# A change to a kernel

A Trainium2 kernel in Tile. Each change is traced through the code before it is run; then its result is given, and at the end why.

## The inputs

From the reference program:

~~~python
D_MODEL = 1024
BATCH = 1
SEQ = 1024
DEPTH = 1
ROPE_THETA = 10000.0
EPS = 1e-6
Q_BLOCK = 128
MLA_HEADS = 4
MLA_Q_RANK = 256
MLA_KV_RANK = 256
MLA_NOPE_DIM = 128
MLA_ROPE_DIM = 64
MLA_V_DIM = 128
DIFF_HEADS = 4
DIFF_QK_DIM = 64
DIFF_V_DIM = 2 * DIFF_QK_DIM
MIX_WIDTH = MLA_HEADS * MLA_V_DIM + DIFF_HEADS * DIFF_V_DIM
IN_SPLITS = (MLA_Q_RANK, MLA_KV_RANK, MLA_ROPE_DIM,
             DIFF_HEADS * 2 * DIFF_QK_DIM, DIFF_HEADS * 2 * DIFF_QK_DIM, DIFF_HEADS * DIFF_V_DIM)
IN_COLS = sum(IN_SPLITS)
N_GROUPS = 4
EXPERTS_PER_GROUP = 8
N_EXPERTS = N_GROUPS * EXPERTS_PER_GROUP
TOP_K = 2
D_EXPERT = 512
MOE_BLOCK = 128
kernel_name = 'hymba_mla_diffattn_hiermoe_encoder'
_drawn_inputs = setup_inputs
def setup_inputs(seed: int = 0) -> dict:
    key = jax.random.key(seed)
    ks = jax.random.split(key, 32)
    f32 = jnp.float32
    L, D = DEPTH, D_MODEL
    def nrm(k, shape, std):
        return jax.random.normal(k, shape, f32) * std
    def gain(k, shape):
        return 1.0 + 0.02 * jax.random.normal(k, shape, f32)
    return {
        'x': nrm(ks[0], (BATCH, SEQ, D), 1.0),
        'c': nrm(ks[1], (BATCH, D), 1.0),
        'w_ada': nrm(ks[2], (L, D, 6 * D), 0.5 * D ** -0.5),
        'b_ada': nrm(ks[3], (L, 6 * D), 0.02),
        'norm1_g': gain(ks[4], (L, D)),
        'w_in': nrm(ks[5], (L, D, IN_COLS), D ** -0.5),
        'q_a_norm_g': gain(ks[6], (L, MLA_Q_RANK)),
        'w_q_up': nrm(ks[7], (L, MLA_Q_RANK, MLA_HEADS * (MLA_NOPE_DIM + MLA_ROPE_DIM)), MLA_Q_RANK ** -0.5),
        'kv_a_norm_g': gain(ks[8], (L, MLA_KV_RANK)),
        'w_kv_up': nrm(ks[9], (L, MLA_KV_RANK, MLA_HEADS * (MLA_NOPE_DIM + MLA_V_DIM)), MLA_KV_RANK ** -0.5),
        'lambda_q1': nrm(ks[10], (L, DIFF_QK_DIM), 0.1),
        'lambda_k1': nrm(ks[11], (L, DIFF_QK_DIM), 0.1),
        'lambda_q2': nrm(ks[12], (L, DIFF_QK_DIM), 0.1),
        'lambda_k2': nrm(ks[13], (L, DIFF_QK_DIM), 0.1),
        'subln_g': gain(ks[14], (L, DIFF_V_DIM)),
        'w_out': nrm(ks[15], (L, MIX_WIDTH, D), MIX_WIDTH ** -0.5),
        'norm2_g': gain(ks[16], (L, D)),
        'w_router_group': nrm(ks[17], (L, D, N_GROUPS), D ** -0.5),
        'b_router_group': nrm(ks[18], (L, N_GROUPS), 0.01),
        'w_router_expert': nrm(ks[19], (L, D, N_EXPERTS), D ** -0.5),
        'b_router_expert': nrm(ks[20], (L, N_EXPERTS), 0.01),
        'w_expert_gate': nrm(ks[21], (L, N_EXPERTS, D, D_EXPERT), D ** -0.5),
        'w_expert_up': nrm(ks[22], (L, N_EXPERTS, D, D_EXPERT), D ** -0.5),
        'w_expert_down': nrm(ks[23], (L, N_EXPERTS, D_EXPERT, D), D_EXPERT ** -0.5),
        'final_norm_g': gain(ks[24], (D,)),
    }
def setup_inputs(seed=0):
    import zlib
    import numpy as np
    out = dict(_drawn_inputs(seed))
    spreads = {}
    factors = {'b_ada': 2.739,
     'norm1_g': 8.0,
     'q_a_norm_g': 8.0,
     'w_q_up': 3.156,
     'kv_a_norm_g': 8.0,
     'lambda_q1': 8.0,
     'lambda_k1': 3.045,
     'lambda_q2': 190.736,
     'lambda_k2': 3.296,
     'subln_g': 8.0,
     'norm2_g': 4.854,
     'b_router_group': 8.0,
     'b_router_expert': 8.0,
     'final_norm_g': 24.636}
    for name, (base, spread) in spreads.items():
        noise = np.random.default_rng([zlib.crc32(name.encode()), seed]).standard_normal(out[name].shape)
        drawn = base * np.exp(spread * noise) if base else spread * noise
        out[name] = __import__('jax').numpy.asarray(drawn.astype(out[name].dtype))
    for name, factor in factors.items():
        out[name] = (out[name] * factor).astype(out[name].dtype)
    return out
~~~

## The kernel

This version passes the check below. Parts that the changes do not touch are left out, as marked.

~~~python
import math
from contextlib import ExitStack
import concourse.bass as bass
import concourse.tile as tile
from concourse import mybir
from concourse.masks import make_identity
from concourse._compat import with_exitstack
F32 = mybir.dt.float32
F32R = mybir.dt.float32r
BF16 = mybir.dt.bfloat16
I32 = mybir.dt.int32
AF = mybir.ActivationFunctionType
ALU = mybir.AluOpType
AX = mybir.AxisListType
PSUM = bass.MemoryType.PSUM
DRAM = bass.MemoryType.DRAM
EPS = 1e-6
D = 1024
S = 1024
NT = 8
NE = 32
DE = 512
C = 96
# ... lines 24 to 29 stand in the diff
T0, T1, T2, T3, TN = 0, 0, 1, 2, 3
SP0, SP1, GU0, NW, NX0 = 2, 3, 13, 14, 4
NX = 2
WL, K0, KS = 7, 80, 4
LAM0 = 0.8 - 0.6 * math.exp(0.0)
@with_exitstack
def tile_hymba(
    ctx, tc, x, c, w_ada, b_ada, norm1_g, w_in, q_a_norm_g, w_q_up, kv_a_norm_g, w_kv_up,
    lambda_q1, lambda_k1, lambda_q2, lambda_k2, subln_g, w_out, norm2_g,
    w_router_group, b_router_group, w_router_expert, b_router_expert,
    w_expert_gate, w_expert_up, w_expert_down, final_norm_g, cos_t, sin_t, out, dbg=None, stop=9,
):
    nc = tc.nc
    V, A, G, T, Y = nc.vector, nc.scalar, nc.gpsimd, nc.tensor, nc.sync
    dbg = dbg or {}
    def f32(ap):
        return ap.bitcast(F32)
    def bcast_rows(src, n, cols):
        return bass.AP(tensor=src.tensor, offset=src.offset, ap=[[0, n], [1, cols]])
    def mm3(ps, ahi, alo, bhi, blo, first, last):
        T.matmul(ps, ahi, bhi, start=first, stop=False)
        T.matmul(ps, ahi, blo, start=False, stop=False)
        T.matmul(ps, alo, bhi, start=False, stop=last)
    consts = ctx.enter_context(tc.tile_pool(name="consts", bufs=1, side="right"))
    dram = ctx.enter_context(tc.tile_pool(name="dram", bufs=1, space=DRAM))
    ident = consts.tile([128, 128], F32, name="ident")
    make_identity(nc, ident)
    ones = consts.tile([128, 128], F32, name="ones")
    V.memset(ones, 1.0)
    epsc = consts.tile([128, 1], F32, name="epsc")
    V.memset(epsc, EPS)
    colsb = consts.tile([128, 72], F32, name="colsb")
# ... lines 62 to 68 left out
    ada_d = dram.tile([1, 6 * D], F32, name="ada_d")
    qk_d = dram.tile([4, 5, 128, S], F32R, name="qk_d")
# ... lines 71 to 74 left out
    h2_d = dram.tile([S, D], F32, name="h2_d")
    x2_d = dram.tile([S, D], F32, name="x2_d")
# ... lines 77 to 81 left out
    xr = x[0].rearrange("(t p) d -> p t d", p=128)
    wi = w_in[0].rearrange("(k p) n -> p k n", p=128)
    RT = dict(reuse_waits="tile")
    cTs, hTs, s1 = ExitStack(), ExitStack(), ExitStack()
    ps1 = s1.enter_context(tc.tile_pool(name="s1ps", bufs=1, space=PSUM, **RT))
# ... lines 87 to 94 left out
    def store(dst, src):
        Y.dma_start(f32(dst), f32(src))
    def w_tiles():
        return (wp.tile([128, 4, 512], F32, name="wraw", tag="wraw", bufs=2),
                wp.tile([128, 4, 512], F32R, name="whi", tag="whi"),
                wp.tile([128, 4, 512], F32R, name="wlo", tag="wlo"))
    def split_w(tiles, src, ks, width):
        raw, hi, lo = (w[:, ks, :width] for w in tiles)
        Y.dma_start(raw, src)
        A.copy(hi, raw)
        V.tensor_sub(lo, raw, f32(hi))
    wa = w_ada[0].rearrange("(p k) n -> p k n", k=8)
    def ada_load(pool, n, bufs):
        w = pool.tile([128, 8, 256], F32, name="adaw", tag="adaw", bufs=bufs)
        Y.dma_start(w, wa[:, :, n * 256:(n + 1) * 256])
        return w
    def ada_sum(pool, w, eng, bufs=4):
        acc = pool.tile([128, 256], F32, name="adaacc", tag="adaacc", bufs=bufs)
        if eng is V:
            V.tensor_scalar(acc, w[:, 0], sc[:, 0:1], None, op0=ALU.mult)
            for k in range(1, 8):
                V.scalar_tensor_tensor(acc, w[:, k], sc[:, k:k + 1], acc, op0=ALU.mult, op1=ALU.add)
        else:
            for k in range(8):
                A.activation(w[:, k], w[:, k], AF.Copy, scale=sc[:, k:k + 1])
            G.tensor_add(w[:, 0:4], w[:, 0:4], w[:, 4:8])
            G.tensor_add(w[:, 0:2], w[:, 0:2], w[:, 2:4])
            G.tensor_add(acc, w[:, 0], w[:, 1])
        return acc
    def in_proj(t, width, w, ps, ds=range(8)):
        for d in ds:
            hi, lo = w[d // 4][1:]
# ... lines 127 to 143 stand in the diff
            V.tensor_mul(t2[:, :, h], ps[:, :, 1 - h],
                         sinb[:, t, h][:, None, :].to_broadcast([128, m, 32]))
        ov = o.rearrange("p m c (h d) -> p m c h d", h=2)
        V.tensor_add(ov[:, :, 0], t1, t2)
        A.copy(ov[:, :, 1], ov[:, :, 0])
    def flip(tiles):
        ptr = ps1.tile([128, 512], F32, name="ptr", tag="tr", bufs=2)
        for i, tl in enumerate(tiles):
            T.transpose(ptr[:, i * 128:(i + 1) * 128], tl, ident)
        return ptr
    def split_q(hi, lo, src, src_lo, hi_lo, scale):
        A.activation(hi, src, AF.Copy, scale=scale)
        V.scalar_tensor_tensor(lo, src_lo, scale, f32(hi_lo), op0=ALU.mult, op1=ALU.subtract)
    def split_v(pool, pz, dst, t):
        vs = pool.tile([128, 2, 512], F32R, name="vs", tag="vs", bufs=2)
        A.copy(vs[:, 0], pz)
        V.tensor_sub(vs[:, 1], pz, f32(vs[:, 0]))
        for l in range(2):
            Y.dma_start(f32(dst[:, :, t, l].rearrange("h p d -> p h d")),
                        f32(vs[:, l].rearrange("p (h d) -> p h d", h=4)))
    def zps():
# ... lines 165 to 170 stand in the diff
        Y.dma_start(cc, c[0].rearrange("(p k) -> p k", k=8))
        A.activation(sc, cc, AF.Silu)
        rows = sr.tile([72, 128], F32, name="rows")
        V.memset(rows, 0.0)
        Y.dma_start(rows[0:48], b_ada[0].rearrange("(k p) -> k p", p=128))
        Y.dma_start(rows[48:56], norm1_g[0].rearrange("(k p) -> k p", p=128))
        Y.dma_start(rows[56:58], q_a_norm_g[0].rearrange("(k p) -> k p", p=128))
        Y.dma_start(rows[58:60], kv_a_norm_g[0].rearrange("(k p) -> k p", p=128))
        Y.dma_start(rows[60:61], subln_g)
        pcol = mps()
        T.transpose(pcol[:, 0:72], rows, ident[:72, :72])
# ... lines 182 to 188 stand in the diff
            A.activation(hThi[:, 6:8, 512:], xt.rearrange("p (a b) -> p a b", a=2), AF.Square, accum_out=st[:, 0:1])
            A.activation(st[:, 1:2], st[:, 0:1], AF.Sqrt, bias=epsc, scale=1.0 / D)
            V.reciprocal(st[:, 2:3], st[:, 1:2])
            if on_act:
                A.activation(xt, xt, AF.Copy, scale=st[:, 2:3])
            else:
                V.tensor_scalar(xt, xt, st[:, 2:3], None, op0=ALU.mult)
        def flip_x(xs, j, half):
            hs = slice(half * 512, half * 512 + 512)
            ptr = flip([xt[:, j * 128:(j + 1) * 128] for xt in xs])
            hf = sa.tile([128, 512], F32, name="hf", tag="hf", bufs=2)
            A.activation(hThi[:, j, hs], ptr, AF.Identity, bias=b1[:, j:j + 1], scale=a1[:, j:j + 1])
            V.tensor_scalar(hf, ptr, a1[:, j:j + 1], b1[:, j:j + 1], op0=ALU.mult, op1=ALU.add)
            V.tensor_sub(hTlo[:, j, hs], hf, f32(hThi[:, j, hs]))
        wq0 = [w_tiles() for _ in range(2)]
        zs = [zps() for t in range(4)]
        adas = [ada_load(sa, 0, 3), ada_load(sa, 4, 3)]
        xs = [load_x(t) for t in range(4)]
        for xt in xs:
            norm_x(xt, False)
        xs2 = []
        t8 = sr.tile([128, 8], F32, name="t8")
        for i in range(4):
            qs = slice(2 * i, 2 * i + 2)
            if i:
                adas = [ada_load(sa, i, 3), ada_load(sa, 4 + i, 3)]
            split_w(wq0[i // 2], wi[:, 2 * i:2 * i + 2, 576:1088], slice(2 * (i % 2), 2 * (i % 2) + 2), 512)
            pab = mps()
            for s, w in enumerate(adas):
                if i == 0 and s == 0:
                    for j in range(2):
                        for k in range(8):
                            T.matmul(pab[:, j:j + 1], w[:, k, j * 128:(j + 1) * 128], sc[:, k:k + 1],
                                     start=k == 0, stop=k == 7)
                    continue
                acc = ada_sum(sa, w, V if s else G, 2)
                for j in range(2):
                    T.matmul(pab[:, 2 * s + j:2 * s + j + 1], acc[:, j * 128:(j + 1) * 128], ones[:, 0:1],
                             start=True, stop=True)
            V.tensor_add(b1[:, qs], pab[:, 0:2], colsb[:, qs])
            V.tensor_add(t8[:, qs], pab[:, 2:4], colsb[:, 8 + 2 * i:10 + 2 * i])
            V.scalar_tensor_tensor(a1[:, qs], t8[:, qs], 1.0, colsb[:, 48 + 2 * i:50 + 2 * i],
                                   op0=ALU.add, op1=ALU.mult)
            for j in range(2 * i, 2 * i + 2):
                flip_x(xs, j, 0)
            for t in range(4):
                in_proj(t, 512, wq0, zs[t], range(2 * i, 2 * i + 2))
            xs2.append(load_x(4 + i))
            norm_x(xs2[i], True)
# ... lines 238 to 245 stand in the diff
        lw = sr.tile([1, 2, 64], F32, name="lw")
        ls = sr.tile([1, 4], F32, name="ls")
        V.tensor_mul(lw, lr[:, 0::2], lr[:, 1::2])
        V.reduce_sum(ls[:, 0:2], lw, axis=AX.X)
        A.activation(ls[:, 2:4], ls[:, 0:2], AF.Exp)
        V.tensor_scalar(ls[:, 0:1], ls[:, 2:3], -1.0, -LAM0, op0=ALU.mult, op1=ALU.add)
        V.tensor_add(ls[:, 1:2], ls[:, 0:1], ls[:, 3:4])
        plam = mps()
        T.matmul(plam[:, 0:1], ones[0:1, :], ls[:, 1:2], start=True, stop=True)
# ... lines 255 to 315 stand in the diff
    Y.dma_start(wr[:, :, 4:36], w_router_expert[0].rearrange("(k p) n -> p k n", p=128))
    Y.dma_start(brt[:, 0:4], b_router_group.to_broadcast([128, 4]))
    Y.dma_start(brt[:, 4:36], b_router_expert.to_broadcast([128, 32]))
    iot = consts.tile([128, 48], F32, name="iot")
    G.iota(iot[:, 0:32], pattern=[[1, 32]], base=0, channel_multiplier=0, allow_small_or_imprecise_dtypes=True)
    G.iota(iot[:, 32:36], pattern=[[-1, 4]], base=4, channel_multiplier=0, allow_small_or_imprecise_dtypes=True)
    G.iota(iot[:, 36:44], pattern=[[-1, 8]], base=8, channel_multiplier=0, allow_small_or_imprecise_dtypes=True)
    i32, d4, d8 = iot[:, 0:32], iot[:, 32:36], iot[:, 36:44]
    lowt = consts.tile([128, 128], BF16, name="lowt")
    onesb = consts.tile([128, 128], BF16, name="onesb")
    G.memset(onesb, 1.0)
    G.memset(lowt, 1.0)
    G.affine_select(lowt, lowt, pattern=[[1, 128]], compare_op=ALU.is_gt, fill=0.0, base=0, channel_multiplier=-1)
    with tc.tile_pool(name="s1c", bufs=2, **RT) as sb:
        w = in_w(1600, 512)
        for t in range(NT):
            if t == 4:
                in_w(0, 256)
# ... lines 334 to 341 stand in the diff
    cTlo = cTp.tile([128, 4, S], F32R, name="cTlo")
    def load_up(wt, n):
        raw, hi, lo = (w.rearrange("p k n -> p (k n)")[:, :2 * n].rearrange("p (k n) -> p k n", k=2) for w in w_tiles())
        Y.dma_start(raw, wt[0].rearrange("(k p) n -> p k n", p=128))
        A.copy(hi, raw)
        V.tensor_sub(lo, raw, f32(hi))
        return hi, lo
    with tc.tile_pool(name="s1d", bufs=2, **RT) as sb:
        for g in range(2):
            width = 320 if g else 256
            w = in_w(256 * g, width)
            for half in range(2):
                if half:
                    if g:
                        up_w = [load_up(w_q_up, 768), load_up(w_kv_up, 1024)]
                    else:
                        in_w(256, 320)
                cns, rps = [], []
                hs = slice(half * 512, half * 512 + 512)
                for t in range(4 * half, 4 * half + 4):
                    pz = zps()
                    in_proj(t, width, w, pz[:, :width])
                    cn = sb.tile([128, 256], F32, name="cn", tag="cn", bufs=6)
                    junk = sb.tile([128, 256], F32, name="junk2", tag="junk2", bufs=1)
                    st = sb.tile([128, 4], F32, name="st2", tag="st2", bufs=4)
                    A.activation(junk, pz[:, :256], AF.Square, accum_out=st[:, 0:1])
                    A.activation(st[:, 1:2], st[:, 0:1], AF.Sqrt, bias=epsc, scale=1.0 / 256)
                    V.reciprocal(st[:, 2:3], st[:, 1:2])
                    V.tensor_scalar(cn, pz[:, :256], st[:, 2:3], None, op0=ALU.mult)
                    cns.append(cn)
                    if g:
                        rp = sb.tile([128, 1, 2, 64], F32, name="rpk", tag="rpk", bufs=5)
                        rope(sb, pz[:, 256:320].rearrange("p (m h d) -> p m h d", m=1, h=2), 1, t, rp)
                        rps.append(rp)
                for j in range(2):
                    jj = 2 * g + j
                    ptr = flip([cn[:, j * 128:j * 128 + 128] for cn in cns])
                    gcol = colsb[:, 56 + jj:57 + jj]
                    A.activation(cThi[:, jj, hs], ptr, AF.Copy, scale=gcol)
                    V.scalar_tensor_tensor(cTlo[:, jj, hs], ptr, gcol, f32(cThi[:, jj, hs]),
                                           op0=ALU.mult, op1=ALU.subtract)
                if g:
                    ptr = flip([rp[:, 0].rearrange("p c d -> p (c d)") for rp in rps])
                    A.copy(K1pe[:, hs], ptr)
                    V.tensor_sub(KLpe[:, hs], ptr[0:64], f32(K1pe[0:64, hs]))
# ... lines 387 to 393 left out
    def load_head(kind, h, part):
        if h >= 4:
            return
        src, v = (mq_d, vm_d) if kind == "m" else (qk_d, vd_d)
# ... lines 398 to 410 left out
    with tc.tile_pool(name="s1e", bufs=2, **RT) as sb:
        load_head("d", 0, 0)
        load_head("d", 0, 1)
        heads["m", 0] = [[tile_a() for _ in range(5)], None]
        def to_m(h, i, hs):
            if h == 0:
                return heads["m", 0][0][i][:, hs], lambda: None
            st = sb.tile([128, 512], F32R, name="stg", tag="stg", bufs=6)
            return st, lambda: store(mq_d[h, i, :, hs], st)
        for h in range(4):
            for src, (whi, wlo), base in ((0, qw, h * 192), (2, kw, h * 256)):
                for half in range(2):
                    hs = slice(half * 512, half * 512 + 512)
                    pz = zps()
                    for r in range(2):
                        mm3(pz, whi[:, r, base:base + 128], wlo[:, r, base:base + 128],
                            cThi[:, src + r, hs], cTlo[:, src + r, hs], r == 0, r == 1)
                    (sh, put_h), (sl, put_l) = to_m(h, src, hs), to_m(h, src + 1, hs)
                    if src == 0:
                        split_q(sh, sl, pz, pz, sh, MSC)
                    else:
                        A.copy(sh, pz)
                        V.tensor_sub(sl, pz, f32(sh))
# ... lines 434 to 437 left out
        for half in range(2):
            hs = slice(half * 512, half * 512 + 512)
            rps = []
            for t in range(4 * half, 4 * half + 4):
                ts = slice(t * 128, t * 128 + 128)
                pz = zps()
                for r in range(2):
                    mm3(pz[:, :256], cThi[:, r, ts], cTlo[:, r, ts], qv[0][:, r], qv[1][:, r], r == 0, r == 1)
                rp = sb.tile([128, 4, 2, 64], F32, name="rpq", tag="rpq", bufs=6)
                rope(sb, pz[:, :256].rearrange("p (m h d) -> p m h d", m=4, h=2), 4, t, rp)
                rps.append(rp)
                pz = zps()
                for r in range(2):
                    mm3(pz, cThi[:, 2 + r, ts], cTlo[:, 2 + r, ts], kv[0][:, r], kv[1][:, r], r == 0, r == 1)
                split_v(sb, pz, vm_d, t)
            for h in range(4):
                ptr = flip([rp[:, h].rearrange("p c d -> p (c d)") for rp in rps])
                st, put = to_m(h, 4, hs)
                split_q(st, st[64:128], ptr, ptr[64:128], st[64:128], MSC)
# ... lines 457 to 460 left out
    if stop <= 1:
        if "qk" in dbg:
            Y.dma_start(dbg["qk"], f32(qk_d))
# ... lines 464 to 466 left out
            Y.dma_start(dbg["ada"][:, 2048:], ada_d[:, 2048:])
            Y.dma_start(dbg["k1"], f32(K1pe))
            Y.dma_start(dbg["kl"], f32(KLpe))
# ... lines 470 to 472 left out
    ps2 = s2.enter_context(tc.tile_pool(name="s2ps", bufs=2, space=PSUM, **RT))
# ... lines 474 to 480 left out
    def scores(ps, parts, n):
        ns = slice(512 * n, 512 * n + 512)
        for i, (l, r) in enumerate(parts):
            T.matmul(ps[:, ns], l, r[:, ns], start=i == 0, stop=i == len(parts) - 1)
# ... lines 485 to 490 left out
    V.tensor_scalar(subg, colsb[:, 60:61], (1.0 - LAM0) * DOWN, None, op0=ALU.mult)
    mhalf = consts.tile([128, 4], F32, name="mhalf")
    V.memset(mhalf, -0.5)
    def neg_max(ps):
        mx = sm.tile([128, 1], F32, name="mx", tag="mx", bufs=6)
        V.reduce_max(mx, ps, axis=AX.X, negate=True)
        return mx
    def expo(ps, nb, z):
        e = ep.tile([128, S], F32, name="e", tag="e")
        A.activation(e, ps, AF.Exp, bias=nb, scale=1.0, accum_out=z)
        return e
    def flip_pt(e, pt, qi, b):
        ptr = ps2.tile([128, 512], F32, name="ptr2", tag="tr")
        for i in range(4):
            T.transpose(ptr[:, i * 128:(i + 1) * 128], e[:, (4 * b + i) * 128:(4 * b + i + 1) * 128], ident)
        q = slice(qi * 128, qi * 128 + 128)
        src = ptr.rearrange("p (k q) -> p k q", k=4)
        hi, lo = pt[b]
        A.copy(hi[:, :, q], src)
        return lambda: V.tensor_sub(lo[:, :, q], src, f32(hi[:, :, q]))
    work, outs = [], []
    def pv(n):
        for _ in range(min(n, len(work))):
            f, k = work.pop(0)
            f(k)
    def queue_pv(vt, pt, done):
        box = []
        def step(k):
            if k == 0:
                box.append(ps2.tile([128, 512], F32, name="po", tag="pv"))
# ... lines 521 to 523 left out
            if k == 7:
                outs.append(done(po))
        work.extend((step, k) for k in range(8))
    def put_mix(po, h, cch):
        kept = h == KEPT and cch == 0
        o = (vp if kept else sm).tile([128, 2, 512], F32R, name="om", tag="om", bufs=2 - kept)
        if kept:
            own.append(o)
        A.copy(o[:, 0], po)
# ... lines 533 to 540 left out
    def diff_out(po, h, cch):
        yield 0
        ysb = sm.tile([128, 512], F32, name="ysb", tag="ysb", bufs=1)
        A.copy(ysb, po)
        sq = sm.tile([128, 512], F32, name="sq", tag="sq", bufs=1)
        A.activation(sq, po, AF.Square, scale=DOWN)
        V.tensor_scalar(sq, sq, 1e36, None, op0=ALU.min)
        yield 0
        pss = ps2.tile([128, 512], F32, name="pss", tag="tr")
        for i in range(4):
            T.matmul(pss[:, i:i + 1], sq[:, i * 128:(i + 1) * 128], ones[:, 0:1], start=True, stop=True)
        r = sm.tile([128, 5, 4], F32, name="r", tag="r")
        V.tensor_scalar(r[:, 0], pss[:, 0:4], 1.0 / 128, EPS * DOWN * DOWN, op0=ALU.mult, op1=ALU.add)
        V.tensor_scalar(r[:, 1], r[:, 0], 2.0 ** 41, None, op0=ALU.is_lt)
        yield 1
        G.tensor_tensor(r[:, 2], r[:, 0], mhalf, op=ALU.pow)
# ... lines 557 to 559 left out
        V.tensor_scalar(r[:, 3], r[:, 3], -0.5, 1.5, op0=ALU.mult, op1=ALU.add)
# ... lines 561 to 564 left out
        for i in range(4):
            T.transpose(prb[:, i * 128:(i + 1) * 128], r[:, 4, i:i + 1].to_broadcast([128, 128]), ident)
        A.copy(sq, prb)
        V.scalar_tensor_tensor(ysb, ysb, subg, sq, op0=ALU.mult, op1=ALU.mult)
# ... lines 569 to 571 left out
    def hook(place):
        if place == 0:
            active.extend([g, next(g)] for g in outs)
            outs.clear()
        for a in list(active):
            if a[1] == place:
                a[1] = next(a[0], None)
                if a[1] is None:
                    active.remove(a)
    pts = {}
    def pt_of(kind, u):
        if u % 4 == 0:
            pts[kind] = [[tile_b(F32R, 4, 512) for _ in range(2)] for _ in range(2)]
# ... lines 585 to 598 left out
    def load_wo(n):
        for k in range(len(wo_raw), len(wo_raw) + n):
            wo_raw.append(tile_a(F32))
            Y.dma_start(wo_raw[k], wo[:, k])
    def split_wo():
        hi, lo = (tile_b(F32R, 2, 1024) for _ in range(2))
        for i in range(2):
            raw = wo_raw[2 * len(WO) + i]
            A.copy(hi[:, i], raw)
            V.tensor_sub(lo[:, i], raw, f32(hi[:, i]))
        WO.append((hi, lo))
    em = ed = half_d = None
    for n in range(32 + OFF + 1):
        u, n = n, n - OFF
        is_m, is_d = 0 <= n < 32, u < 32
        if is_m:
            h, qt = divmod(n, 8)
            qs = slice(qt * 128, qt * 128 + 128)
# ... lines 617 to 623 left out
        if half_d:
# ... lines 625 to 627 left out
            G.tensor_scalar(e2, e2, zd[:, 3:4], 1.0, op0=ALU.mult, op1=ALU.mult)
            for b in range(2):
                bs = slice(512 * b, 512 * b + 512)
                G.tensor_add(e1[:, bs], e1[:, bs], e2[:, bs])
# ... lines 632 to 641 left out
        if em is not None:
# ... lines 643 to 646 left out
        if em is not None:
            lo()
        pv(P1)
        if is_d:
            h, qt = divmod(u, 8)
            qs = slice(qt * 128, qt * 128 + 128)
            tl = heads["d", h][0]
            zd = sm.tile([128, 4], F32, name="zd", tag="zd", bufs=6)
            ps = s_tile()
            for b in range(2):
                scores(ps, [(tl[0][:, qs], tl[2]), (tl[0][0:64, qs], tl[4][0:64])], b)
            nb = neg_max(ps)
        if is_m:
            V.reciprocal(zm[:, 1:2], zm[:, 0:1])
            G.tensor_scalar(em2, em2, zm[:, 1:2], 1.0, op0=ALU.mult, op1=ALU.mult)
        if em is not None:
# ... lines 663 to 666 left out
        if ed is not None:
            pt = pt_of("d", u - 1)
            lo = flip_pt(ed, pt, (u - 1) % 4, 0)
        if is_d:
            e1 = expo(ps, nb, zd[:, 0:1])
        if ed is not None:
            lo()
        if is_d:
            ps = s_tile()
            for b in range(2):
                scores(ps, [(tl[1][:, qs], tl[3]), (tl[1][64:128, qs], tl[4][64:128])], b)
# ... lines 678 to 682 left out
            nb = neg_max(ps)
            V.reciprocal(zd[:, 2:3], zd[:, 0:1])
            G.tensor_scalar(e1, e1, zd[:, 2:3], 1.0, op0=ALU.mult, op1=ALU.mult)
        if ed is not None:
            lo = flip_pt(ed, pt, (u - 1) % 4, 1)
        if is_d:
            half_d = (e1, expo(ps, nb, zd[:, 1:2]), zd)
        if ed is not None:
            chunk_done("d", u - 1)
        pv(2)
        if ed is not None:
# ... lines 694 to 705 left out
    mixt, pms, xt3, x2s, sts, h2s, hTs3 = ({} for _ in range(7))
    def load_x(t):
        xt3[t] = tile_a(F32)
        Y.dma_start(xt3[t], xr[:, t])
    def load_mix(t):
        mixt[t] = vp.tile([128, NT, 2, 128], F32R, name="vt", tag="vt")
        if t < 4:
            for ks in (slice(0, KEPT), slice(KEPT + 1, 8)):
# ... lines 714 to 716 left out
    def out_proj(t, ks, n):
        if (t, n) not in pms:
            pms[t, n] = pmp.tile([128, 512], F32, name="pm", tag="pm")
        ns = slice(n * 512, n * 512 + 512)
# ... lines 721 to 731 left out
    while work or outs or active:
        for place in range(3):
            hook(place)
# ... lines 735 to 739 left out
        if turn == T2:
            load_x(0)
# ... lines 742 to 761 left out
    G.iota(tok, pattern=[[128, NT]], base=-BIG, channel_multiplier=1, allow_small_or_imprecise_dtypes=True)
    halves = xbp.tile([128, 2 * NT, 2], F32, name="halves")
    G.iota(halves[:, :, 0].rearrange("p (t k) -> p t k", k=2), pattern=[[1, NT], [0, 2]], base=-64,
           channel_multiplier=0, allow_small_or_imprecise_dtypes=True)
    G.iota(halves[:, :, 1], pattern=[[0, 2 * NT]], base=0, channel_multiplier=1, allow_small_or_imprecise_dtypes=True)
    iot_s = xbp.tile([128, C], F32, name="iot_s")
    G.iota(iot_s, pattern=[[1, C]], base=0, channel_multiplier=0, allow_small_or_imprecise_dtypes=True)
    xbufs = []
    def x_buf(pool):
        xbufs.append(pool.tile([C, D], F32, name="xb%d" % len(xbufs)))
        G.memset(xbufs[-1], 0.0)
    def gather(xb, gi):
        G.indirect_dma_start(out=xb, out_offset=None, in_=h2_d,
                             in_offset=bass.IndirectOffsetOnAxis(ap=gi, axis=0),
                             bounds_check=S - 1, oob_is_err=False)
    ps3 = s3.enter_context(tc.tile_pool(name="s3ps", bufs=2, space=PSUM, **RT))
    rc = s3.enter_context(tc.tile_pool(name="rc", bufs=1, **RT))
    sp = s3.enter_context(tc.tile_pool(name="sp", bufs=1, **RT))
    def row(off, r):
        Y.dma_start(r, ada_d[:, off:off + D].to_broadcast(list(r.shape)))
        return r
    def residual(t, n):
# ... lines 784 to 786 left out
        ns = slice(n * 512, n * 512 + 512)
# ... lines 788 to 793 left out
    def norm2(t):
        st = sts[t]
        V.tensor_add(st[:, 2:3], st[:, 0:1], st[:, 1:2])
        V.tensor_scalar(st[:, 3:4], st[:, 2:3], 1.0 / D, EPS, op0=ALU.mult, op1=ALU.add)
        G.tensor_tensor(st[:, 4:5], st[:, 3:4], mhalf[:, 0:1], op=ALU.pow)
        V.tensor_scalar(st[:, 5:6], st[:, 3:4], st[:, 4:5], st[:, 4:5], op0=ALU.mult, op1=ALU.mult)
        V.tensor_scalar(st[:, 5:6], st[:, 5:6], -0.5, 1.5, op0=ALU.mult, op1=ALU.add)
        V.tensor_mul(st[:, 6:7], st[:, 5:6], st[:, 4:5])
        h2s[t] = tile_a(F32)
        for n in range(2):
            ns = slice(n * 512, n * 512 + 512)
            V.scalar_tensor_tensor(h2s[t][:, ns], x2s[t][:, ns], st[:, 6:7], G2[:, ns], op0=ALU.mult, op1=ALU.mult)
            V.tensor_add(h2s[t][:, ns], h2s[t][:, ns], B2[:, ns])
        Y.dma_start(h2_d[t * 128:(t + 1) * 128], h2s[t])
    def flip_h2(t):
        hTs3[t] = tile_a(F32).rearrange("p (k q) -> p k q", k=8)
        for b in range(2):
            ptr = ps3.tile([128, 512], F32, name="ptr3", tag="tr")
            for i in range(4):
                j = 4 * b + i
                T.transpose(ptr[:, i * 128:(i + 1) * 128], h2s[t][:, j * 128:(j + 1) * 128], ident)
            A.copy(hTs3[t][:, 4 * b:4 * b + 4], ptr.rearrange("p (k q) -> p k q", k=4))
    def logits(t):
        pl = ps3.tile([128, 512], F32, name="pl", tag="rt")
        for j in range(8):
            T.matmul(pl[:, 0:36], hTs3[t][:, j], wr[:, j], start=j == 0, stop=j == 7)
# ... lines 820 to 824 left out
        V.reduce_max(m, v, axis=AX.X)
# ... lines 826 to 829 left out
        V.reduce_max(kk, k, axis=AX.X)
        V.tensor_tensor(o, k, kk[:, :, None].to_broadcast([128, n, w]), op=ALU.is_equal)
    def choose(ts):
# ... lines 833 to 840 left out
        for k in range(2):
            o = small([NA, 8], "o%d" % k)[:, :n]
            top_hot(o, M2[:, k, ts], es, d8)
            if k == 0:
                V.scalar_tensor_tensor(es, o, -3.0e38, es, op0=ALU.mult, op1=ALU.add)
# ... lines 846 to 848 left out
    def rank(ts):
        pc = ps3.tile([128, 512], F32, name="pc", tag="rt")
        for i, t in enumerate(range(ts.start, ts.stop)):
            before = [OB[:, u] for u in range(ts.start, t)] + ([obs] if ts.start else [])
            o = pc[:, i * NE:(i + 1) * NE]
            T.matmul(o, lowt, OB[:, t], start=True, stop=not before)
            for j, b in enumerate(before):
                T.matmul(o, onesb, b, start=False, stop=j == len(before) - 1)
        if ts.start:
            for j, b in enumerate([obs] + [OB[:, u] for u in range(ts.start, ts.stop)]):
                T.matmul(pc[:, (NT - NA) * NE:(NT - NA + 1) * NE], onesb, b, start=j == 0, stop=j == NT - NA)
        return pc
    def spread(o, vals, ts, eng):
        m, n = 2 * (ts.stop - ts.start), vals.shape[2]
        oh = OH[:, ts].rearrange("p t k e -> p (t k) e")
        eng.tensor_mul(o.rearrange("p a (b c) -> p a b c", c=NE), oh[:, :, None, :].to_broadcast([128, m, n, NE]),
                       vals[:, :, :, None].to_broadcast([128, m, n, NE]))
    def place(ts, pc):
# ... lines 867 to 874 left out
    def table(ps, vals, ts):
        at, v, t0 = AT[ts.start], vals[ts.start], ts.start
        n = v.shape[2]
        for i in range(2 * (ts.stop - t0)):
            T.matmul(ps[:C, 0:n], at[:, i], v[:, i],
# ... lines 880 to 886 left out
    def weigh(ts, eng):
        n = ts.stop - ts.start
        ge, em, gs = GE[:, ts], EM[:, ts], small([NA], "gs")[:, :n]
        V.reduce_sum(gs, ge, axis=AX.X)
        V.scalar_tensor_tensor(gs, em, 1.0, gs, op0=ALU.add, op1=ALU.mult)
# ... lines 892 to 901 left out
        spread(EW[ts.start], w3, ts, eng)
    def keep_pos(ts):
# ... lines 904 to 907 left out
        V.scalar_tensor_tensor(pos[:, ts], RK[:, ts], float(NE), pos[:, ts], op0=ALU.mult, op1=ALU.add)
# ... lines 909 to 921 left out
    gate1 = row(2 * D, rc.tile([128, D], F32, name="gate1"))
    B2 = row(3 * D, rc.tile([128, D], F32, name="B2"))
    G2 = row(4 * D, rc.tile([128, D], F32, name="G2"))
    n2 = tile_a(F32)
    Y.dma_start(n2, norm2_g.to_broadcast([128, D]))
    load_x(1)
# ... lines 928 to 933 left out
    def load_w(n, eng=Y):
        while len(raws) < min(n, 6 * NE):
# ... lines 936 to 939 left out
            eng.dma_start(r, (wg, wu)[i // 2][e, :, 4 * (i % 2):4 * (i % 2) + 4] if kind == "g" else
                          wd[e, :, :, 512 * i:512 * i + 512])
    def load_free(key):
        used.add(key)
        while NW <= len(raws) < 6 * NE:
# ... lines 945 to 949 left out
    def split_e(raw, half):
        hi, lo = (tile_a().rearrange("p (k f) -> p k f", k=2) for _ in range(2))
        A.copy(hi, raw[:, 2 * half:2 * half + 2])
        V.tensor_sub(lo, raw[:, 2 * half:2 * half + 2], f32(hi))
# ... lines 954 to 956 left out
    def split_to(n):
        while len(splits) < min(n, 8 * NE):
            e, ch = divmod(len(splits), 8)
# ... lines 960 to 962 left out
            splits.append(split_e(raws[key], ch % 2))
            if ch % 2:
                load_free(key)
    tA, tB = slice(0, NA), slice(NA, NT)
    for t in range(NT + 1):
# ... lines 968 to 970 left out
        elif t < NT:
# ... lines 972 to 977 left out
        if t == NT:
            load_w(GU0)
            split_to(SP0)
            weigh(tA, G)
# ... lines 982 to 987 left out
        if t == 0:
            residual(t, 0)
            V.scalar_tensor_tensor(G2, G2, 1.0, n2, op0=ALU.add, op1=ALU.mult)
        if t == NA + 1:
            choose(tA)
            EI, EW, AT = (pair_tile(w) for w in (2 * NE, 3 * NE, C))
            spread(EI[0], halves[:, 0:2 * NA], tA, G)
            so = small([NE], "so")
            V.reduce_sum(so, OB[:, tA].rearrange("p t e -> p e t"), axis=AX.X)
            G.tensor_copy(obs, so)
            soften(tA)
        if t == NT - 1:
            place(tA, pcA)
        if t + 2 < NT:
            load_mix(t + 2)
            load_x(t + 2)
# ... lines 1004 to 1012 left out
    G.memset(xb0, 0.0)
    pid, pwt = (pmp.tile([128, 512], F32, name="pt3", tag="pm") for _ in range(2))
# ... lines 1015 to 1020 left out
    place(tB, pcB)
    table(pid, EI, tB)
    tgf = sp.tile([C, NE], F32, name="tgf", tag="tgf")
    V.tensor_scalar(tgf, pid[:C, 0:NE], 128.0, 8192.0, op0=ALU.mult, op1=ALU.add)
# ... lines 1025 to 1047 left out
    ps4 = s4.enter_context(tc.tile_pool(name="s4ps", bufs=2, space=PSUM, **RT))
    xp = s4.enter_context(tc.tile_pool(name="xp", bufs=1, **RT))
# ... lines 1050 to 1052 left out
    gate2 = row(5 * D, xp.tile([C, D], F32, name="gate2"))
# ... lines 1054 to 1060 left out
    st = xp.tile([128, NT, 4], F32, name="st5")
    tlast = xp.tile([C, 1], F32, name="tlast")
    def further_blocks():
        G.memset(blk, 0.0)
        G.iota(thr, pattern=[[C, NR - 1]], base=C, channel_multiplier=0, allow_small_or_imprecise_dtypes=True)
        G.iota(io, pattern=[[1, NBM]], base=0, channel_multiplier=0, allow_small_or_imprecise_dtypes=True)
# ... lines 1067 to 1083 left out
        V.tensor_scalar(ei[:, 1], ei[:, 1], float(C * NE), float(C * NE), op0=ALU.mult, op1=ALU.add)
# ... lines 1085 to 1091 left out
    def scatter(y, si):
        G.indirect_dma_start(out=x2_d, out_offset=bass.IndirectOffsetOnAxis(ap=si, axis=0),
                             in_=y, in_offset=None, bounds_check=S - 1, oob_is_err=False, compute_op=ALU.add)
    def flip4(src, b):
        ptr = ps4.tile([128, 512], F32, name="ptr4", tag="tr")[:, 0:4 * C]
        for i in range(4):
            j = 4 * b + i
            T.transpose(ptr[:, i * C:(i + 1) * C], src[:, j * 128:(j + 1) * 128], ident[:C, :C])
        return ptr
# ... lines 1101 to 1107 left out
    def hidden_T(hm):
        ptr = flip4(hm, 0)
        hT = mp.tile([128, 4, C], F32, name="hmT", tag="hmT")
        V.tensor_copy(hT.rearrange("p a b -> p (a b)"), ptr)
        return hT
    def down(hT, w, y, n, wcol):
        e, w = (w, raws["d", w, n]) if isinstance(w, int) else (None, w)
        pd = ps4.tile([128, 512], F32, name="pd", tag="pd")[:C]
        for k in range(4):
            T.matmul(pd, hT[:, k], w[:, k], start=k == 0, stop=k == 3)
        ns = slice(n * 512, n * 512 + 512)
        V.scalar_tensor_tensor(y[:, ns], pd, wcol, gate2[:, ns], op0=ALU.mult, op1=ALU.mult)
        load_free(("d", e, n))
    def y_tile():
        return mp.tile([C, D], F32, name="y4", tag="y4")
# ... lines 1123 to 1127 left out
    def x_T(xb):
        xT = mp.tile([128, 2, 8, C], F32R, name="xT", tag="xT")
        for b in range(2):
            ptr = flip4(xb, b)
            o = [xT[:, l, 4 * b:4 * b + 4].rearrange("p a b -> p (a b)") for l in range(2)]
            A.copy(o[0], ptr)
            V.tensor_sub(o[1], ptr, f32(o[0]))
        return xT
    def chunk(ps, xT, e, ch):
        split_to(8 * e + ch + 1 + (LEAD if e < ES else LEAD1))
        hi, lo = splits[8 * e + ch]
        for k2 in range(2):
            k = 2 * (ch % 4) + k2
            mm3(ps, xT[:, 0, k], xT[:, 1, k], hi[:, k2], lo[:, k2], k == 0, k == 7)
    for i in range(1, NX):
        x_in(i)
    load_w(NW, G)
# ... lines 1145 to 1147 left out
    for e in range(NE):
# ... lines 1149 to 1170 left out
        if e == NE - 2:
            fg = tile_a(F32)
            lastp, nums = (tile_a(d)[:C] for d in (F32R, F32))
            G.iota(nums, pattern=[[1, S]], base=0, channel_multiplier=0, allow_small_or_imprecise_dtypes=True)
# ... lines 1175 to 1179 left out
    for t in range(NT):
        if t % 2 == 0:
            pair = tile_b(F32, 2, D)
# ... lines 1183 to 1194 left out
    def add_last(t):
        for n in range(2):
            ps = half_ps(("pg", "pu")[n], 128)
# ... lines 1198 to 1203 left out
        A.activation(mos[t], xs[t], AF.Square, accum_out=st[:, t, 0:1])
# ... lines 1205 to 1230 left out
        V.tensor_scalar(blk, blk, 1.0, None, op0=ALU.add)
# ... lines 1232 to 1298 left out
~~~

## The check

Each version is built for the chip and then run in the instruction-level simulator with its race detector on. The run must end, and the outputs must be finite and agree with the reference within bounds. A version can fail by a data race, a semaphore race, a deadlock, NaN or inf, wrong values, a read of memory that it has not written, or a refusal by the build. The simulator fills memory that was never written with NaN and refuses most reads of bytes that still belong to an earlier tile. Tile gives a tile its slot at its first write; tiles of one tag take their slots in the order in which the code first writes them, while other ready work may be reordered; a deadlock over slots is found when the kernel is built.

## Change 1, to the kernel above

~~~diff
--- before.py
+++ after.py
@@ -24,6 +24,12 @@
 MSC = 192 ** -0.5
 DSC = 64 ** -0.5
 P1 = 1
+AB = 3
+KO = 4
+ADV = tuple(range(32))
+AS = (2, 2, 2, 2, 2, 2, 2, 2)
+AC = (2, 2, 2, 2, 2, 2, 2, 2)
+W1, W2, TQ = 2, 7, 0
 PF = 6
 ON_POOL = (0, 3)
 LAG = 2
@@ -127,17 +133,14 @@
             mm3(ps, hThi[:, d, t * 128:(t + 1) * 128], hTlo[:, d, t * 128:(t + 1) * 128],
                 hi[:, d % 4, :width], lo[:, d % 4, :width], d == 0, d == 7)
     w_ahead = {}
-    def in_w(col, width):
-        if col in w_ahead:
-            return w_ahead[col]
-        w = [w_tiles() for _ in range(2)]
-        for j in range(2):
+    def in_w(col, width, parts=2):
+        w = w_ahead.setdefault(col, [])
+        for j in range(len(w), parts):
+            w.append(w_tiles())
             split_w(w[j], wi[:, 4 * j:4 * j + 4, col:col + width], slice(0, 4), width)
-        w_ahead[col] = w
         return w
-    def rope(pool, ps, m, t, o):
-        t1 = pool.tile([128, m, 2, 32], F32, name="rt1", tag="rt1")
-        t2 = pool.tile([128, m, 2, 32], F32, name="rt2", tag="rt2")
+    def rope(pool, ps, m, t, o, tmp=None):
+        t1, t2 = tmp or [pool.tile([128, m, 2, 32], F32, name=n, tag=n) for n in ("rt1", "rt2")]
         cb = cosb[:, t][:, None, None, :].to_broadcast([128, m, 2, 32])
         V.tensor_mul(t1, ps, cb)
         for h in range(2):
@@ -165,6 +168,11 @@
         return ps1.tile([128, 512], F32, name="pz", tag="z", bufs=4)
     def mps():
         return ps1.tile([128, 512], F32, name="pmi", tag="mi", bufs=2)
+    def turn_q(rps, h, i, st, hs):
+        ptr = flip([rp[:, 2 * h + i].rearrange("p c d -> p (c d)") for rp in rps])
+        r = slice(64, 128) if i == 0 else slice(0, 64)
+        split_q(st, st[r], ptr, ptr[r], st[r], DSC)
+        store(qk_d[h, i, :, hs], st)
     sc = consts.tile([128, 8], F32, name="sc")
     with tc.tile_pool(name="s1a", bufs=2, **RT) as sa, tc.tile_pool(name="s1r", bufs=1, **RT) as sr:
         cc = sr.tile([128, 8], F32, name="cc")
@@ -182,7 +190,8 @@
         V.tensor_copy(colsb, pcol[:, 0:72])
         def load_x(t):
             xt = sa.tile([128, D], F32, name="xt", tag="xt", bufs=8)
-            Y.dma_start(xt, xr[:, t])
+            if t is not None:
+                Y.dma_start(xt, xr[:, t])
             return xt
         def norm_x(xt, on_act):
             st = sa.tile([128, 4], F32, name="st", tag="st", bufs=4)
@@ -238,8 +247,41 @@
         Y.dma_start(cosb, cos_t.rearrange("(t p) d -> p t d", p=128))
         Y.dma_start(sinb[:, :, 1], sin_t.rearrange("(t p) d -> p t d", p=128))
         V.tensor_scalar(sinb[:, :, 0], sinb[:, :, 1], -1.0, None, op0=ALU.mult)
-        for j in range(8):
-            flip_x(xs2, j, 1)
+        def adaw():
+            return sa.tile([128, 8, 256], F32, name="adaw", tag="adaw", bufs=3)
+        def rope_q(pz, t, rp):
+            tmp = adaw()
+            rope(None, pz.rearrange("p (m h d) -> p m h d", m=8, h=2), 8, t, rp,
+                 [tmp[:, 2 * k:2 * k + 2].rearrange("p a (b c d) -> p (a b) c d", c=2, d=32) for k in range(2)])
+        def turn_half(rps, h, hs):
+            stg = sa.tile([128, 2, 512], F32R, name="xt", tag="xt", bufs=8)
+            for c in range(2):
+                turn_q(rps, h, c, stg[:, c], hs)
+        rps, at, zs2 = [], [0] * 4, []
+        for i in range(4):
+            rps.append(load_x(None).rearrange("p (m c d) -> p m c d", m=8, c=2))
+            rope_q(zs[i], i, rps[i])
+            zs[i] = None
+            for j in range(2 * i, 2 * i + 2):
+                flip_x(xs2, j, 1)
+            if i == 2:
+                in_w(1088, 512, 1)
+            zs2.append(zps())
+            if i == 3:
+                in_proj(7, 512, wq0, zs2[3], range(4))
+                at[3] = 4
+                in_w(1088, 512)
+            for k in range(i + 1):
+                in_proj(4 + k, 512, wq0, zs2[k], range(at[k], 2 * i + 2))
+                at[k] = 2 * i + 2
+                if i == 3:
+                    if k % 2 == 0:
+                        pair = adaw().rearrange("p (n a) (b c d) -> p n (a b) c d", n=2, c=2, d=64)
+                    rps.append(pair[:, k % 2])
+                    rope_q(zs2[k], 4 + k, rps[4 + k])
+                    turn_half(rps[0:4], k, slice(0, 512))
+        for h in range(4):
+            turn_half(rps[4:8], h, slice(512, 1024))
         lr = sr.tile([1, 4, 64], F32, name="lr")
         for i, l in enumerate((lambda_q1, lambda_k1, lambda_q2, lambda_k2)):
             Y.dma_start(lr[:, i], l)
@@ -255,61 +297,66 @@
         V.tensor_copy(nlam, plam[:, 0:1])
     aps = ExitStack()
     ap = aps.enter_context(tc.tile_pool(name="s1m", bufs=2, side="right", **RT))
-    ada_next, ada_open = [8], []
-    def ada_piece(eng):
-        n = ada_next[0]
-        ada_next[0] += 1
-        ada_open.append((n, ada_sum(ap, ada_load(ap, n, 2), eng)))
-        ada_close(2)
-    ADA = ("", "G", "GVV", "GVV", "VG", "VG", "VG", "VG", "V", "", "", "")
-    def ada_pieces(place):
-        for e in ADA[place]:
-            ada_piece(V if e == "V" else G)
-    def ada_close(left):
-        while len(ada_open) > left:
-            n, acc = ada_open.pop(0)
-            pr = mps()
-            T.matmul(pr[0:1, :256], ones[:, 0:1], acc, start=True, stop=True)
-            br = ap.tile([1, 256], F32, name="br", tag="br")
-            cs = slice(n * 256, n * 256 + 256)
-            Y.dma_start(br, b_ada[:, cs])
-            V.tensor_add(br, pr[0:1, :256], br)
-            Y.dma_start(ada_d[:, cs], br)
+    aw, acc = {}, {}
+    def ada_in(i):
+        if i < 32:
+            v, k = divmod(i, 8)
+            aw[i] = ap.tile([128, D], F32, name="aw", tag="aw", bufs=AB)
+            Y.dma_start(aw[i], wa[:, k, (2 + v) * D:(3 + v) * D])
+    def ada_out(v):
+        pr = mps()
+        for j in range(8):
+            T.matmul(pr[:, j:j + 1], acc[v][:, j * 128:(j + 1) * 128], ones[:, 0:1], start=True, stop=True)
+        col = ap.tile([128, 8], F32, name="col", tag="col")
+        V.tensor_add(col, pr[:, 0:8], colsb[:, 16 + 8 * v:24 + 8 * v])
+        Y.dma_start(ada_d[0, (2 + v) * D:(3 + v) * D].rearrange("(j p) -> p j", p=128), col)
+    def ada_add(n):
+        for _ in range(n):
+            i = ada_at[0]
+            ada_at[0] += 1
+            if i == 0:
+                for k in range(AB):
+                    ada_in(k)
+            v, k = divmod(i, 8)
+            if k == KO and v:
+                ada_out(v - 1)
+            w = aw.pop(i)
+            if k == 0:
+                acc[v] = ap.tile([128, D], F32, name="acc", tag="acc")
+                G.tensor_scalar(acc[v], w, sc[:, 0:1], 1.0, op0=ALU.mult, op1=ALU.mult)
+            elif i in ADV:
+                V.scalar_tensor_tensor(acc[v], w, sc[:, k:k + 1], acc[v], op0=ALU.mult, op1=ALU.add)
+            else:
+                G.tensor_scalar(w, w, sc[:, k:k + 1], 1.0, op0=ALU.mult, op1=ALU.mult)
+                G.tensor_add(acc[v], acc[v], w)
+            ada_in(i + AB)
+    ada_at = [0]
     with tc.tile_pool(name="s1b", bufs=2, **RT) as sb:
-        for which in range(2):
-            w = in_w(1088, 512) if which else wq0
-            for half in range(2):
-                if half:
-                    in_w(1600 if which else 1088, 512)
-                rps = []
-                hs = slice(half * 512, half * 512 + 512)
-                for t in range(4 * half, 4 * half + 4):
-                    if which == half == 0:
-                        pz = zs[t]
-                    else:
-                        pz = zps()
-                        in_proj(t, 512, w, pz)
-                    rp = sb.tile([128, 8, 2, 64], F32, name="rp", tag="rp", bufs=5)
-                    rope(sb, pz.rearrange("p (m h d) -> p m h d", m=8, h=2), 8, t, rp)
-                    rps.append(rp)
-                for h in range(4):
-                    if which:
-                        kl = sb.tile([128, 512], F32R, name="kl", tag="stg", bufs=6)
-                    for i in range(2):
-                        ptr = flip([rp[:, 2 * h + i].rearrange("p c d -> p (c d)") for rp in rps])
-                        st = sb.tile([128, 512], F32R, name="stg", tag="stg", bufs=6)
-                        if which:
-                            A.copy(st, ptr)
-                            r = slice(64 * i, 64 * i + 64)
-                            V.tensor_sub(kl[r], ptr[r], f32(st[r]))
-                            store(qk_d[h, 2 + i, :, hs], st)
-                        else:
-                            r = slice(64, 128) if i == 0 else slice(0, 64)
-                            split_q(st, st[r], ptr, ptr[r], st[r], DSC)
-                            store(qk_d[h, i, :, hs], st)
-                    if which:
-                        store(qk_d[h, 4, :, hs], kl)
-                ada_pieces(2 * which + half)
+        w = in_w(1088, 512)
+        nb1 = 0
+        for half in range(2):
+            if half:
+                in_w(1600, 512)
+            rps = []
+            hs = slice(half * 512, half * 512 + 512)
+            for t in range(4 * half, 4 * half + 4):
+                pz = zps()
+                in_proj(t, 512, w, pz)
+                rp = sb.tile([128, 8, 2, 64], F32, name="rp", tag="rp", bufs=5)
+                rope(sb, pz.rearrange("p (m h d) -> p m h d", m=8, h=2), 8, t, rp)
+                rps.append(rp)
+                ada_add(AS[nb1])
+                nb1 += 1
+            for h in range(4):
+                kl = sb.tile([128, 512], F32R, name="kl", tag="stg", bufs=6)
+                for i in range(2):
+                    st = sb.tile([128, 512], F32R, name="stg", tag="stg", bufs=6)
+                    ptr = flip([rp[:, 2 * h + i].rearrange("p c d -> p (c d)") for rp in rps])
+                    A.copy(st, ptr)
+                    r = slice(64 * i, 64 * i + 64)
+                    V.tensor_sub(kl[r], ptr[r], f32(st[r]))
+                    store(qk_d[h, 2 + i, :, hs], st)
+                store(qk_d[h, 4, :, hs], kl)
     wr = consts.tile([128, 8, 36], F32, name="wr")
     brt = consts.tile([128, 36], F32, name="brt")
     Y.dma_start(wr[:, :, 0:4], w_router_group[0].rearrange("(k p) n -> p k n", p=128))
@@ -334,8 +381,8 @@
             pz = zps()
             in_proj(t, 512, w, pz)
             split_v(sb, pz, vd_d, t)
-            ada_pieces(4 + t)
-        ada_close(0)
+            ada_add(AC[t])
+        ada_out(3)
     aps.close()
     cTp = cTs.enter_context(tc.tile_pool(name="cT", bufs=1, side="right", **RT))
     cThi = cTp.tile([128, 4, S], F32R, name="cThi")
~~~

### Trace

1. The diff, hunk by hunk.
 - Constants `AB`, `KO`, `ADV`, `AS`, `AC` are added, together with `W1, W2, TQ`, which no printed line uses.
 - `in_w` can load one half of a weight pair. It touches tags `wraw`, `whi`, `wlo`.
 - `rope` takes optional temporaries in place of `rt1`/`rt2`.
 - `turn_q` is new: PSUM tag `tr`, `qk_d[h, 0..1]`.
 - `load_x(None)` makes an `xt` tile without a load.
 - The second half of `s1a` now interleaves q rope, flips and projections over tags `xt` (8), `adaw` (3), `z` (4) and `tr` (2).
 - The ada work for columns 2048 to 6143 is rewritten with tags `aw` (3), `acc` (2), `col` (2) and PSUM `mi`. It ends in a transposing store to `ada_d`.
 - `s1b` keeps only the k part, and `s1c` calls `ada_add` and `ada_out(3)`.

2. `in_w`. `w = w_ahead.setdefault(col, [])` and `range(len(w), parts)`. The call `in_w(1088, 512, 1)` makes part 0 from k rows 0..3. The later `in_w(1088, 512)` runs j = 1 only, and the one in `s1b` runs nothing. Columns 1600, 0 and 256 are made whole once and then returned. `in_proj` indexes `w[d // 4][1:]`, and both entries exist before `s1b` reads them. Indices hold.

3. Slots of `whi`/`wlo`: could the early part 0 block? The pool's `bufs` is on a left-out line. Part 0 at i = 2 may have to wait for `wq0[0]`, whose last readers are `in_proj(7, 512, wq0, zs2[3], range(4))` and earlier calls. None of these reads the 1088 tiles, so the wait has no path back to itself, and other ready work may be issued first. At i = 3, `at[0..2]` are already 6 and `at[3]` is 4, so everything after that call reads only `wq0[1]`. Part 1 therefore waits at most on finished or independent work.

4. Projection ranges. i = 0: k = 0 does d 0..1. i = 1: k = 0 does 2..3, k = 1 does 0..3. i = 2: k = 0 and 1 do 4..5, k = 2 does 0..5. i = 3: t = 7 does 0..3, then k = 0..2 do 6..7 and k = 3 does 4..7. Every token tile gets d = 0 (start) once, d = 7 (stop) once, each d once and in order. The rows of `hThi` needed are d ≤ 2i+1, written by `flip_x(xs2, j, 1)` for j = 2i and 2i+1 before the projections of that trip. `norm_x`, which uses `hThi[:, 6:8, 512:]` as scratch, ran for all four `xs2` in the previous loop, before j = 6, 7 are written.

5. PSUM `z`, four banks. `zs[0..3]` are full. In trip i `rope_q(zs[i], ...)` reads bank i's tile, and then `zs2[i]` is created and first written in the same trip. Each new first write needs only a read that comes earlier in code. The groups are open in separate tiles, and the PSUM page limits the flag clearing of `first_mm` to one bank, so no group's bits are cleared by another.

6. Tag `xt`, 8 slots of 4096 bytes. Before the loop `xs` (4) and `xs2` (4) fill it. `rps[0..3]` take the slots of `xs`, whose last read was `flip_x(xs, 7, 0)`. At i = 3 the four `stg` tiles (2 × 512 × 4 = 4096 bytes) need the slots of `xs2`, last read by `flip_x(xs2, 7, 1)` earlier in that trip. The last four `stg` tiles need earlier slots: `rps[0..3]` are last read by `turn_half(rps[0:4], 3, ...)`, which precedes them. First-write order is that same order, so there is no cycle.

7. Tag `adaw`, 3 slots. Does holding two pairs starve the temporaries? First writes at i = 3 are: tmp for t = 3, tmp t = 4, pair A, tmp t = 5, tmp t = 6, pair B, tmp t = 7. With A and B live, tmp t = 7 needs the slot of tmp t = 6, which is freed by the `V.tensor_add` ending that rope. Pair B itself follows the release of tmp t = 5. The peak is exactly 3 and each wait looks backwards.

8. Views. `tmp[:, 2k:2k+2]` is [128, 2, 256]; with c = 2, d = 32 it gives b = 4 and [128, 8, 2, 32], with steps 256 = 4 × 64 that merge. `pair` is [128, 8, 256] viewed with n = 2, a = 4, b = 2, giving [128, 2, 8, 2, 64], so `pair[:, k % 2]` is [128, 8, 2, 64]. `rope` writes both c halves, so `flip` sees no unwritten byte. `cosb` and `sinb` are loaded, and the negated half made, just above the loop.

9. `turn_q` keeps the old r choice: lower half for i = 1, upper for i = 0. `stg[:, c]` is fully written by the activation, then `st[r]` is replaced by the low part in place. Stores go to `qk_d[h, c, :, 0:512]` with tokens 0..511 and to 512:1024 with `rps[4:8]`. All 4 × 2 × 2 pieces are present.

10. Ada sums. `sum(AS) + sum(AC)` is 16 + 16 = 32, covering v = 0..3, k = 0..7. i = 0 loads 0, 1, 2, and each finished i loads i + 3; `aw` holds three. i = 0, 8, 16, 24 start `acc[v]` on GpSimd with `op1=ALU.mult` by 1.0; the rest are Vector accumulations, since `ADV` holds all 32. Operands are SBUF, and both tensors start at partition 0, so the Vector page's quadrant hazard is absent. `acc` has two slots: `acc[v-1]` is read at k = 4 of v, before `acc[v+1]` begins.

11. `ada_out`. Eight one-column matmuls sum `acc` over partitions; each is its own group and nothing is added later, so cleared bits in the bank do no harm. Bias rows of `b_ada` stand in `colsb` as column k = 128-wide block k, and block (2+v)·8 = 16+8v matches the slice. For v = 3 it is 40:48, still b_ada. The destination element (j, p) is (2+v)·1024 + 128j + p, matching `col[p, j]`. `ada_out` runs at i = 12, 20, 28 and after the loop, so 2048..6143 is complete before the `row` reads.

12. Is that store legal? Its DRAM side has step 128 in the last dim, thus 1024 four-byte elements. The DMA page in the Trainium skill says a strided last dim lowers to one descriptor per element, which is slow but runs. With 128 partitions over 16 engines it is 64 data descriptors each, far below 65,535. SBUF partitions come from dim 0. Whether the builder polices such patterns is not shown.

13. Space in `s1m`: before, 2 × 8 KiB + 4 × 1 KiB + 2 × 1 KiB = 22 KiB; now 3 × 4 + 2 × 4 KiB plus two small `col` tiles, about 20 KiB. `s1a` gets no new tag, and `s1b` keeps its tags.

14. Remaining `s1b` order: `st` is written before `kl`; each h needs three of six `stg` slots, and `kl` is written in both partition halves before its store. No fault.

15. Weighing. No failing line is found. The riskiest new access is the reuse of `adaw` for both pairs and temporaries; it closes because `rope_q(zs2[k], 4 + k, rps[4 + k])` finishes with each temporary before the next is written. The residual risks are the strided `ada_d` store at build time and the unseen `wp` buffer count. The forecast is a pass.

Verdict before the run: it passes the check (chance of passing: 82 in 100).

### Result

The version passed the check.

## Why change 1 passed

A near version produced NaN or inf:

~~~text
NonfiniteError: ada_d_78 has 24576 nan elements, 25%
~~~

From that version to this one:

~~~diff
--- before.py
+++ after.py
@@ -25,4 +25,9 @@
 DSC = 64 ** -0.5
 P1 = 1
+AB = 3
+KO = 4
+ADV = tuple(range(32))
+AS = (2, 2, 2, 2, 2, 2, 2, 2)
+AC = (2, 2, 2, 2, 2, 2, 2, 2)
 W1, W2, TQ = 2, 7, 0
 PF = 6
@@ -293,26 +298,41 @@
     aps = ExitStack()
     ap = aps.enter_context(tc.tile_pool(name="s1m", bufs=2, side="right", **RT))
-    ada_next, ada_open = [8], []
-    def ada_piece(eng):
-        n = ada_next[0]
-        ada_next[0] += 1
-        ada_open.append((n, ada_sum(ap, ada_load(ap, n, 2), eng)))
-        ada_close(2)
-    ADA = ("", "G", "GVV", "GVV", "VG", "VG", "VG", "VG", "V", "", "", "")
-    def ada_pieces(place):
-        for e in ADA[place]:
-            ada_piece(V if e == "V" else G)
-    def ada_close(left):
-        while len(ada_open) > left:
-            n, acc = ada_open.pop(0)
-            pr = mps()
-            T.matmul(pr[0:1, :256], ones[:, 0:1], acc, start=True, stop=True)
-            br = ap.tile([1, 256], F32, name="br", tag="br")
-            cs = slice(n * 256, n * 256 + 256)
-            Y.dma_start(br, b_ada[:, cs])
-            V.tensor_add(br, pr[0:1, :256], br)
-            Y.dma_start(ada_d[:, cs], br)
+    aw, acc = {}, {}
+    def ada_in(i):
+        if i < 32:
+            v, k = divmod(i, 8)
+            aw[i] = ap.tile([128, D], F32, name="aw", tag="aw", bufs=AB)
+            Y.dma_start(aw[i], wa[:, k, (2 + v) * D:(3 + v) * D])
+    def ada_out(v):
+        pr = mps()
+        for j in range(8):
+            T.matmul(pr[:, j:j + 1], acc[v][:, j * 128:(j + 1) * 128], ones[:, 0:1], start=True, stop=True)
+        col = ap.tile([128, 8], F32, name="col", tag="col")
+        V.tensor_add(col, pr[:, 0:8], colsb[:, 16 + 8 * v:24 + 8 * v])
+        Y.dma_start(ada_d[0, (2 + v) * D:(3 + v) * D].rearrange("(j p) -> p j", p=128), col)
+    def ada_add(n):
+        for _ in range(n):
+            i = ada_at[0]
+            ada_at[0] += 1
+            if i == 0:
+                for k in range(AB):
+                    ada_in(k)
+            v, k = divmod(i, 8)
+            if k == KO and v:
+                ada_out(v - 1)
+            w = aw.pop(i)
+            if k == 0:
+                acc[v] = ap.tile([128, D], F32, name="acc", tag="acc")
+                G.tensor_scalar(acc[v], w, sc[:, 0:1], 1.0, op0=ALU.mult, op1=ALU.mult)
+            elif i in ADV:
+                V.scalar_tensor_tensor(acc[v], w, sc[:, k:k + 1], acc[v], op0=ALU.mult, op1=ALU.add)
+            else:
+                G.tensor_scalar(w, w, sc[:, k:k + 1], 1.0, op0=ALU.mult, op1=ALU.mult)
+                G.tensor_add(acc[v], acc[v], w)
+            ada_in(i + AB)
+    ada_at = [0]
     with tc.tile_pool(name="s1b", bufs=2, **RT) as sb:
         w = in_w(1088, 512)
+        nb1 = 0
         for half in range(2):
             if half:
@@ -326,4 +346,6 @@
                 rope(sb, pz.rearrange("p (m h d) -> p m h d", m=8, h=2), 8, t, rp)
                 rps.append(rp)
+                ada_add(AS[nb1])
+                nb1 += 1
             for h in range(4):
                 kl = sb.tile([128, 512], F32R, name="kl", tag="stg", bufs=6)
@@ -336,5 +358,4 @@
                     store(qk_d[h, 2 + i, :, hs], st)
                 store(qk_d[h, 4, :, hs], kl)
-            ada_pieces(2 + half)
     wr = consts.tile([128, 8, 36], F32, name="wr")
     brt = consts.tile([128, 36], F32, name="brt")
@@ -361,6 +382,6 @@
             in_proj(t, 512, w, pz)
             split_v(sb, pz, vd_d, t)
-            ada_pieces(4 + t)
-        ada_close(0)
+            ada_add(AC[t])
+        ada_out(3)
     aps.close()
     cTp = cTs.enter_context(tc.tile_pool(name="cT", bufs=1, side="right", **RT))
~~~

The likeliest break was coverage of `ada_d`: every column from 2048 to 6143 must be written before the `row` reads. `AS` and `AC` sum to 16 + 16 = 32 steps of the loop in `ada_add`, which `divmod(i, 8)` makes four vectors of eight. `if k == KO and v:` stores vectors 0, 1 and 2 at i = 12, 20 and 28, and `ada_out(3)` stores the last.

The near version kept the old piece list but called it only as `ada_pieces(2 + half)` and `ada_pieces(4 + t)`. Place 1 of `ADA`, a single `"G"`, was never reached. The full list has 1 + 3 + 3 + 8 + 1 = 16 pieces, n = 8 to 23; without place 1 there are 15, so n = 23, columns 5888 to 6143, was never stored.

`gate2 = row(5 * D, ...)` reads columns 5120 to 6143 into 96 rows, 98304 elements. The gap is 256 of 1024 columns, 25%, and 96 × 256 = 24576, the message's exact count. The original kernel was protected by `ada_pieces(2 * which + half)`, which visited place 1. The code sets the requirement that each column read be written; the simulator's NaN fill exposes the gap.

On a chip. No chip run of this version is shown, and a pass in the simulator leaves that open.

The trace in hindsight. The forecast was right. Steps 10 and 11 decided it: 32 additions, stores at i = 12, 20, 28 and after the loop, covering 2048 to 6143 before the `row` reads. Step 15 ranked `adaw` reuse as the riskiest access, while the near run shows that ada coverage was the live risk; the trace had already closed it. Step 3 rested on the left-out buffer count of `wp`, and step 12 left open whether the builder takes the strided store; the pass settles both for build and simulator.

To carry over. When a change drops or renumbers calls that index a schedule list, count the pieces still issued and match the columns stored against every later read of that DRAM tile.
